# A change to a kernel

A Trainium2 kernel in raw Bass. Each change is traced through the code before it is run; then its result is given, and at the end why.

## The inputs

From the reference program:

~~~python
D_MODEL = 1024
BATCH = 1
SEQ = 1024
DEPTH = 1
DEC_BATCH = 1
DEC_SEQ = 64
PAST_LEN = 512
CHUNK = 64
EPS = 1e-6
SSD_HEADS = 8
SSD_HEAD_DIM = 64
SSD_INNER = SSD_HEADS * SSD_HEAD_DIM
SSD_GROUPS = 2
SSD_STATE = 64
CONV_W = 4
CONV_CH = SSD_INNER + 2 * SSD_GROUPS * SSD_STATE
FOX_HEADS = 4
FOX_HEAD_DIM = 64
FOX_INNER = FOX_HEADS * FOX_HEAD_DIM
FOX_BLOCK = 128
MLP_GROUPS = 4
MLP_GROUP_DIM = 64
MLP_INNER = MLP_GROUPS * MLP_GROUP_DIM
MLP_CHUNK = 128
D_MIX = SSD_INNER + FOX_INNER + MLP_INNER
PROJ_SIZES = (SSD_INNER, CONV_CH, SSD_HEADS, FOX_INNER, FOX_INNER, FOX_INNER, FOX_HEADS, MLP_INNER, MLP_INNER)
D_PROJ = SSD_INNER + CONV_CH + SSD_HEADS + 3 * FOX_INNER + FOX_HEADS + 2 * MLP_INNER
PEER_HEADS = 8
PEER_KEYS = 128
PEER_EXPERTS = PEER_KEYS * PEER_KEYS
PEER_D_KEY = 256
PEER_TOPK = 16
PEER_BLOCK = 256
kernel_name = "hymba_ssd_fox_chunkmlp_peer_stream_step"
~~~

The reference program's inputs, by name, type and shape:

~~~text
x_prompt: float32 [1, 1024, 1024]
x_sample: float32 [1, 64, 1024]
c_prompt: float32 [1, 1024]
c_sample: float32 [1, 1024]
cache_fox_k: float32 [1, 1, 512, 4, 64]
cache_fox_v: float32 [1, 1, 512, 4, 64]
cache_fox_logf: float32 [1, 1, 512, 4]
state_ssm: float32 [1, 1, 8, 64, 64]
state_conv: float32 [1, 1, 3, 768]
norm1_g: float32 [1, 1024]
norm2_g: float32 [1, 1024]
w_ada: float32 [1, 1024, 6144]
b_ada: float32 [1, 6144]
w_in: float32 [1, 1024, 2572]
conv_w: float32 [1, 4, 768]
conv_b: float32 [1, 768]
dt_bias: float32 [1, 8]
a_log: float32 [1, 8]
d_skip: float32 [1, 8]
ssd_norm_g: float32 [1, 512]
q_norm_g: float32 [1, 64]
k_norm_g: float32 [1, 64]
fgate_b: float32 [1, 4]
w_s: float32 [1, 4, 128, 128]
b_s: float32 [1, 4, 128]
w_out: float32 [1, 1024, 1024]
peer_wq: float32 [1, 1024, 2048]
peer_keys: float32 [1, 8, 2, 128, 128]
peer_u: float32 [1, 16384, 1024]
peer_v: float32 [1, 16384, 1024]
~~~

## The kernel

This version passes the check below. Parts that the changes do not touch are left out, as marked.

~~~python
from contextlib import ExitStack
import concourse.bass as bass
from concourse import mybir
F32 = mybir.dt.float32
U32 = mybir.dt.uint32
ALU = mybir.AluOpType
ACT = mybir.ActivationFunctionType
X = mybir.AxisListType.X
P = 128
DM = 1024
KD = DM // P
SEQ, TS, PAST = 1024, 64, 512
NT = SEQ // P
# ... lines 14 to 18 left out
FH, FD = 4, 64
CB = 6 * KD
GONE = -1e30
AUG = 97
PH, PK, TK = 8, 128, 16
# ... lines 24 to 29 stand in the diff
S_BIAS, S_SIGN, S_ALOG, S_DSKIP, S_GSSD, S_GQ, S_GK, S_BS = 0, 12, 24, 32, 40, 552, 616, 680
class Chain:
    def __init__(self, eng, sem):
        self.eng, self.sem, self.base, self.n = eng, sem, 0, 0
    def __call__(self, ins):
# ... lines 35 to 39 left out
class Steps:
    def __init__(self, eng, sem):
        self.eng, self.sem, self.n = eng, sem, 0
    def mark(self, ins):
        ins.then_inc(self.sem, 1)
        self.n += 1
    def after(self):
        self.eng.wait_ge(self.sem, self.n)
def prev(eng, sem, value):
    if not isinstance(value, int) or value > 0:
        eng.wait_ge(sem, value)
def build(nc, a, o):
    with ExitStack() as ctx:
        sems = {}
        def sb(name, shape, dt=F32):
            return ctx.enter_context(nc.sbuf_tensor(name, shape, dt))
        def sem(name):
            if name not in sems:
                sems[name] = ctx.enter_context(nc.semaphore(name))
            return sems[name]
        bank = [ctx.enter_context(nc.psum_tensor(f"bank{i}", [P, 512], F32)) for i in range(8)]
        xmid = nc.dram_tensor("xmid", [SEQ + P, DM], F32).ap()
        ident, ones, upto, after = (sb(n, [P, P]) for n in ("ident", "ones", "upto", "after"))
        maskq = sb("maskq", [P, P])
        small = sb("small", [P, 684])
        modc = sb("modc", [P, CB, 2])
        gain1, gain2 = sb("gain1", [P, KD, 2]), sb("gain2", [P, KD, 2])
# ... lines 67 to 76 left out
        def sa(name, shape, dt=F32):
            return PA.enter_context(nc.sbuf_tensor(name, shape, dt))
        with PA:
# ... lines 80 to 129 left out
            T_OF = lambda n: TS if FIRST(n) else P
            AT_OF = lambda n: TS if FIRST(n) else 0
            HIST = lambda n: n - 1 if n else NPAST
# ... lines 133 to 137 left out
            def _(sp):
                sp.dma_start(xn[0:TS, :], a["x_sample"]).then_inc(sem("x_in"), 16)
# ... lines 140 to 146 left out
                for dst, src in ((badac[:, :], a["b_ada"]), (n1c[:, :], a["norm1"]), (n2c[:, :], a["norm2"]),
# ... lines 148 to 150 left out
                    sp.dma_start(dst, src).then_inc(s_smallin, 16)
# ... lines 152 to 165 left out
                def stores(n, T, kd, vd, fdst, xrow, xsrc, xnext):
                    prev(sp, sem("xmid_ready"), n)
# ... lines 168 to 185 left out
                sp.dma_start(o["mlpv"], vn[0:TS, :]).then_inc(sem("vn_stored"), 16)
# ... lines 187 to 191 left out
                for t in range(NT):
                    rows = slice(t * P, t * P + P)
                    stores(t + 1, P, o["kp"][rows, :], o["vp"][rows, :], o["fp"][rows, :], xmid[rows, :], a["x_prompt"][rows, :], a["x_prompt"][t * P + P:t * P + 2 * P, :] if t < NT - 1 else None)
                sp.wait_ge(sem("state"), NT + 1)
                for g in range(G):
                    sp.dma_start(o["ssm_p"][64 * g:64 * g + 64, :], st[64 * g:64 * g + 64, 256 * g:256 * g + 256]).then_inc(sem("state_stored"), 16)
                sp.wait_ge(sem("conv_hist"), NT + 1)
# ... lines 199 to 202 left out
            def _(pool):
                pool.memset(hT[:, :, TS:P], 0.0).then_inc(sem("silc_clear"), 1)
# ... lines 205 to 208 left out
                for tile, cmp, fill, step, chan in ((ident, ALU.not_equal, 1.0, -1, 1), (upto, ALU.is_ge, 0.0, 1, -1), (after, ALU.is_gt, 0.0, -1, 1),
                                                    (maskq, ALU.is_ge, GONE, -1, 1)):
                    last = pool.affine_select(out=tile[:, :], in_=tile[:, :], pattern=[[step, P]], compare_op=cmp, fill=fill, base=0, channel_multiplier=chan)
# ... lines 212 to 241 left out
            def _(pe):
# ... lines 243 to 288 left out
                def tile(n):
                    T, HT, last = T_OF(n), HIST(n), n == NT
# ... lines 291 to 310 left out
                    for together in ((vfd, um_), (qk, z_)) if FIRST(n) else ((vfd,), (qk,), (z_,), (um_,)):
                        for k in range(KD):
                            for i, (bk, col, w, name) in enumerate(together):
                                at = TS * i
# ... lines 315 to 369 left out
                    pe.wait_ge(sem("M"), n + 1)
# ... lines 371 to 397 left out
                    def weigh(h):
                        pe.wait_ge(sem("pT_exp"), KEYS_BEFORE(n) + (HB(n) + 1) * (h + 1))
                        probs, own = ((pT, pT[:, 8, :]), (pT2, pown))[h % 2]
# ... lines 401 to 422 left out
                    for half in range(2):
                        pe.wait_ge(sem("mixT"), 2 * n + half + 1)
                        for c, k in [(c, k) for k in range(4 * half, 4 * half + 4) for c in range(2)] if FIRST(n) else [(c, k) for c in range(2) for k in range(4 * half, 4 * half + 4)]:
                            at = AT_OF(n) * c
# ... lines 427 to 431 left out
            def _(act):
# ... lines 433 to 460 left out
                def tile(n):
                    T, HT, last = T_OF(n), HIST(n), n == NT
# ... lines 463 to 542 left out
            def _(dve):
# ... lines 544 to 551 left out
                def modulated(bk, at, half, gain, nrm, gain_at):
                    hs = slice(24 * half, 24 * half + 24)
# ... lines 554 to 564 left out
                def x_gained(n):
# ... lines 566 to 568 left out
                    prev(dve, sem("um_mm"), n)
# ... lines 570 to 575 left out
                for i in range(2 * KD):
                    if i >= 2:
                        dve.wait_ge(sem("gate_row"), i - 1)
                    dve.tensor_scalar(diag[:, i % 2, :], ident[:, :], modc[:, 16 + i % KD, i // KD:i // KD + 1], None, ALU.mult).then_inc(sem("diag"), 1)
# ... lines 580 to 589 left out
                for j in range(NPAST):
# ... lines 591 to 595 left out
                    dve.tensor_tensor(fcar[:, :], fcar[:, :], bank[5][:, 8:8 + FH], ALU.add).then_inc(sem("past_sum_used"), 1)
                    dve.wait_ge(sem("past_sum_used"), j + 1)
                def tile(n):
                    T, HT, last = T_OF(n), HIST(n), n == NT
# ... lines 600 to 602 left out
                    prev(dve, sem("state_mm"), n)
                    for tap in range(4):
                        for b in range(NB):
                            if tap == 0:
                                ins = dve.tensor_scalar(xc[:, b, 0:T], xbc[:, b, 0:T], cwc[:, b, 0:1], cbc[:, b:b + 1], ALU.mult, ALU.add)
                            else:
                                ins = dve.scalar_tensor_tensor(xc[:, b, 0:T], xbc[:, b, tap:tap + T], cwc[:, b, tap:tap + 1], xc[:, b, 0:T], ALU.mult, ALU.add)
# ... lines 610 to 617 left out
                    prev(dve, sem("v_stored"), n * 16)
# ... lines 619 to 624 left out
                    prev(dve, sem("f_stored"), n * 16)
# ... lines 626 to 628 left out
                    prev(dve, sem("out_mm"), n)
# ... lines 630 to 632 left out
                    dve.tensor_reduce(qs[0:T, :], sq[0:T, :].rearrange("p (h d) -> p h d", d=FD), X, ALU.add).then_inc(sem("qk_sum"), 1)
                    dve.wait_ge(sem("qk_rstd"), n + 1)
                    prev(dve, sem("k_stored"), n * 16)
                    for dst, at, gcol in ((qa, 0, S_GQ), (ka, 4, S_GK)):
# ... lines 637 to 639 left out
                        ins = dve.tensor_tensor(d, d, bc(small[0:T, gcol:gcol + FD].rearrange("p (h d) -> p h d", h=1), [T, FH, FD]), ALU.mult)
# ... lines 641 to 650 left out
                    dve.tensor_tensor(fcar[:, :], fcar[:, :], bank[7][:, 400:404], ALU.add).then_inc(sem("sums_used"), 1)
                    dve.wait_ge(sem("xtok_mm"), n + 1)
                    prev(dve, sem("state_mm"), n)
                    dve.tensor_copy(xtok[0:T, 0:384], bank[0][0:T, 0:384])
                    then(dve.tensor_copy(xtok[0:T, 384:640], bank[1][0:T, 0:256]))
                    for g in range(G):
                        ins = dve.tensor_tensor(cbm[0:T, g, 0:T], bank[g][0:T, 384:384 + T], upto[0:T, 0:T], ALU.mult)
# ... lines 658 to 666 left out
                    for g in range(G):
                        ins = dve.tensor_tensor(e4[:, g], e4[:, g], bc(cbm[0:T, g:g + 1, 0:T], [T, 4, T]), ALU.mult)
                    ins.then_inc(sem("M"), 1)
# ... lines 670 to 677 left out
                    prev(dve, sem("hist_max"), HIST_BEFORE(n + 1))
# ... lines 679 to 689 left out
                    prev(dve, sem("mlp_mm"), n)
                    then(dve.tensor_tensor(vn[0:T, :], cen[0:T, :], cen[0:T, :], ALU.mult))
                    dve.tensor_reduce(var[0:T, :], g3(vn[0:T, :]), X, ALU.add).then_inc(sem("v_var"), 1)
# ... lines 693 to 701 left out
                    for g in range(G):
                        r, c = slice(64 * g, 64 * g + 64), slice(256 * g, 256 * g + 256)
                        ins = dve.tensor_tensor(h3(st[r, c]), h3(st[r, c]), bc(cdec[r, 4 * g:4 * g + 4].rearrange("p (h d) -> p h d", d=1), [64, 4, HD]), ALU.mult)
                    then(ins)
                    for g in range(G):
                        r, c = slice(64 * g, 64 * g + 64), slice(256 * g, 256 * g + 256)
                        ins = dve.tensor_tensor(st[r, c], st[r, c], bank[4][r, c], ALU.add)
                    ins.then_inc(sem("state"), 1)
                    prev(dve, sem("xmid_stored"), n * 16)
# ... lines 711 to 727 left out
                    for c in range(2):
                        part = slice(AT_OF(n) * c, AT_OF(n) * c + T)
                        ins = dve.tensor_tensor(mix[0:T, 512 * c:512 * c + 512], bank[4 + c][part, :], g1row[part, ci, 512 * c:512 * c + 512], ALU.mult)
                    then(ins)
                    dve.tensor_tensor(mix[0:T, :], mix[0:T, :], xt[0:T, :], ALU.add).then_inc(sem("xmid_ready"), 1)
# ... lines 733 to 737 left out
                then(dve.memset(fcar[:, :], 0.0))
                for n in range(1, NT + 1):
                    tile(n)
        with ExitStack() as PB:
            def sp_(name, shape, dt=F32):
# ... lines 743 to 766 stand in the diff
            block = PB.enter_context(nc.Block())
# ... lines 768 to 777 stand in the diff
            FOLDS = (0, 1, 2, 3, 8, 9, 10, 11, 4, 5, 6, 7, 12, 13, 14, 15)
            NF = len(FOLDS) // 2
            SUM_BANK = lambda n: 0 if n % 2 else 6
            FINISH_AT = 3
            SECOND_HALF = 2 * TK // BATCH
# ... lines 783 to 789 stand in the diff
            @block.sync
            def _(sp):
                for half in (slice(0, TS), slice(TS, P)):
                    sp.dma_start(xs[0][half, :], xmid[SEQ:SEQ + TS, :]).then_inc(sem("xm_in"), 16)
                sp.wait_ge(sem("xmid_stored"), 16 * (NT + 1))
# ... lines 795 to 801 stand in the diff
                            cols = slice(512 * c, 512 * c + 512)
                            sp.wait_ge(sem("y_last"), c + 1)
                            sp.dma_start(o["yp"][(n - 1) * P:n * P, cols], yout[:, cols]).then_inc(sem("y_stored"), 16)
                        continue
                    sp.wait_ge(sem("y_ready"), n + 1)
                    if n + 2 <= NT:
                        sp.dma_start(xs[n % 2][:, :], xmid[(n + 1) * P:(n + 2) * P, :]).then_inc(sem("xm_in"), 16)
                    if n:
                        sp.dma_start(o["yp"][(n - 1) * P:n * P, :], yout[:, :]).then_inc(sem("y_stored"), 16)
                    else:
                        for c in range(2):
                            sp.dma_start(o["ys"][:, 512 * c:512 * c + 512], yout[TS * c:TS * c + TS, 512 * c:512 * c + 512]).then_inc(sem("y_stored"), 16)
                sp.wait_ge(sem("y_stored"), 16 * (NT + 3))
            @block.gpsimd
            def _(pool):
                pool.iota(iota[:, :], [[1, TK]], base=0, channel_multiplier=0, allow_small_or_imprecise_dtypes=True).then_inc(sem("iota"), 1)
                for n in range(NT + 1):
                    for k in range(SLOTS(n)):
                        if k == 0 or n == 0 and k == 2 * TK:
                            pool.wait_ge(sem("routed"), n + 2 if n else k // (2 * TK) + 1)
# ... lines 822 to 828 stand in the diff
                    pe.wait_ge(sem("diag2"), i + 1)
                    if i >= 8 and i % 4 == 0:
                        pe.wait_ge(sem("row2_read"), i // 4 - 1)
# ... lines 832 to 841 stand in the diff
                        if stage == AT_S[0]:
                            pe.wait_ge(sem("h2T"), n + 1)
                        mm = pe.matmul(bank[2 + c][:, :], h2T[:, k, 0:P], wk[:, k, 512 * c:512 * c + 512], start=(k == 0), stop=(k == KD - 1))
# ... lines 845 to 867 stand in the diff
                    i, b = FOLDS[at], 2 * (at % 2)
                    if at >= 2:
                        pe.wait_ge(sem("folded"), at - 1)
                        pe.wait_ge(sem("folded_dve"), min(at - 1, NF))
                    for k in range(KD):
                        mm = pe.matmul(bank[b + k // 4][:, (k % 4) * P:(k % 4 + 1) * P], wqT[:, i, k * P:(k + 1) * P], cand[:, i * PK:(i + 1) * PK], start=True, stop=True)
                    mm.then_inc(sem("fold"), 1)
                def sample_scores(half):
                    pe.wait_ge(sem("folded"), NF * (half + 1))
                    if half:
                        pe.wait_ge(sem("s_copied"), 2)
                    for k in range(KD):
                        for c in range(2):
                            q, part = 2 * c + half, slice(TS * c, TS * c + TS)
                            mm = pe.matmul(bank[4 + c][part, :], h2T[:, k, part], wk[:, k, 512 * q:512 * q + 512], start=(k == 0), stop=(k == KD - 1), tile_position=(0, TS * c))
                            if k == KD - 1:
                                mm.then_inc(sem("s_mm"), 1)
                for at in range(NF):
# ... lines 886 to 916 stand in the diff
            @block.scalar
            def _(act):
                own = Steps(act, sem("act_steps"))
# ... lines 920 to 928 stand in the diff
                        act.activation(rs2[:, :], rs2[:, :], ACT.Exp, scale=-0.5).then_inc(sem("rs2"), 1)
# ... lines 930 to 937 stand in the diff
                        act.wait_ge(sem("s_mm"), n * 4 + c + 1)
                        act.wait_ge(sem("routed"), n + 1)
# ... lines 940 to 953 stand in the diff
                    for k in ks:
                        ins = act.activation(wt[:, k:k + 1], ge[:, k:k + 1], ACT.Copy, scale=gates[:, k:k + 1])
# ... lines 956 to 962 stand in the diff
                    for c in range(1 if at < NF else 2):
                        ins = act.activation(wk[:, 4 * c:4 * c + 4, i * PK:(i + 1) * PK], bank[b + c][:, :].rearrange("p (k n) -> p k n", k=4), ACT.Copy)
                    ins.then_inc(sem("folded"), 1)
                def sample_copied(half):
                    for c in range(2):
                        part = slice(TS * c, TS * c + TS)
                        act.wait_ge(sem("s_mm"), 2 * half + c + 1)
                        act.activation(s[part, 512 * half:512 * half + 512], bank[4 + c][part, :], ACT.Copy).then_inc(sem("s_copied"), 1)
# ... lines 971 to 977 stand in the diff
                for at in range(2, NF):
                    folded(at)
                act.wait_ge(sem("h2T_mm"), 1)
                for k in range(4, KD):
                    ins = act.activation(h2T[:, k, :], bank[7][:, (k - 4) * P:(k - 3) * P], ACT.Identity, scale=gain2[:, k, 1:2], bias=modc[:, 24 + k, 1:2])
# ... lines 983 to 1004 stand in the diff
                            for stage in stages(n, j):
                                front(n + 1, stage)
            @block.vector
            def _(dve):
# ... lines 1009 to 1027 stand in the diff
                    for i in rows_of:
                        seg = work[:, i * width:(i + 1) * width]
                        if step in (0, 3):
                            ins = dve.max(v[:, i, half], seg)
                        elif step in (1, 4):
                            ins = dve.max_index(ix[:, i, half], v[:, i, half], seg)
                        else:
                            ins = dve.match_replace(seg, v[:, i, half], seg, 2 * GONE)
                    own.mark(ins)
                def pairs(c):
                    hs = slice(2 * c, 2 * c + 2)
                    of = lambda i: tv[:, 4 * c:4 * c + 4].rearrange("p (h i) a -> p h i a", i=2)[:, :, i, :]
                    own.after()
# ... lines 1041 to 1043 left out
                def where(c):
                    hs = slice(2 * c, 2 * c + 2)
# ... lines 1046 to 1051 left out
                def looked_up(c, i, step):
                    hs, at, e = slice(2 * c, 2 * c + 2), (af, bf)[i], (e1, e2)[i]
                    part = s[:, 512 * c:512 * c + 512]
                    s4 = part.rearrange("p (h a b) -> p h a b", h=2, a=TK)
                    own.after()
                    if step == 0:
                        ins = dve.tensor_tensor(part.rearrange("p (a b) -> p a b", b=TK), at[:, hs].rearrange("p h k -> p (h k)").unsqueeze(2).broadcast_to([P, 2 * TK, TK]),
                                                iota[:, :].unsqueeze(1).broadcast_to([P, 2 * TK, TK]), ALU.is_equal)
                    elif step == 1:
                        ins = dve.tensor_tensor(s4, s4, tf[:, 4 * c:4 * c + 4].rearrange("p (h i) a -> p h i a", i=2)[:, :, i, :].unsqueeze(2).broadcast_to([P, 2, TK, TK]), ALU.mult)
# ... lines 1062 to 1064 left out
                def search(n, c, step):
                    rows4, heads2 = range(4 * c, 4 * c + 4), range(2 * c, 2 * c + 2)
                    if step == 0:
                        dve.wait_ge(sem("s_copied"), n * 4 + c + 1 if n else 2 * c + 2)
# ... lines 1069 to 1076 left out
                    else:
                        for half in (2 * step - 11, 2 * step - 10):
                            own.after()
                            top16((bs, bp), cand, heads2, TK * TK, half)
                def tail(c, step, last):
                    if step == 0:
                        where(c)
                    if last and step < 2:
                        for part in range(3):
                            looked_up(c, step, part)
                    elif not last:
                        if step < 3:
                            looked_up(c, 0, step)
                        elif step == 3:
                            looked_up(c, 1, 0)
                            looked_up(c, 1, 1)
# ... lines 1093 to 1118 stand in the diff
                            tail(c, step - 8, c == 3)
                        if 0 <= step < 8:
                            search(n, c, step)
                    if stage == AT_INDEX:
                        chosen(n, slice(0, PH))
                    if stage == AT_GATES:
                        gated(n, slice(0, PH), n + 2)
# ... lines 1126 to 1141 stand in the diff
                        dve.tensor_tensor(yout[:, :], yout[:, :], xs[n % 2][:, :], ALU.add).then_inc(sem("y_ready"), 1)
                    else:
                        for c in range(2):
                            part, cols = slice(TS * c, TS * c + TS), slice(512 * c, 512 * c + 512)
                            ins = dve.tensor_tensor(yout[part, cols], yout[part, cols], xs[0][part, cols], ALU.add)
                        ins.then_inc(sem("y_ready"), 1)
                def sample_second(j):
# ... lines 1149 to 1152 left out
                    if j == LAST_INDEX:
                        chosen(0, slice(2, 4))
                    if j == LAST_GATES:
                        gated(0, slice(2, 4), 2)
                for step in range(8):
                    search(0, 0, step)
                tail(0, 0, True)
# ... lines 1160 to 1166 stand in the diff
                        if n and j == FINISH_AT:
                            finish(n - 1)
# ... lines 1169 to 1175 stand in the diff
                dve.wait_ge(sem("y_stored"), NT * 16 + 16)
# ... lines 1177 to 1183 stand in the diff
    import numpy as np
    import concourse.bacc as bacc
    from concourse.bass_utils import run_bass_kernel_spmd
    w = {k: np.asarray(v)[0] if k not in ("x_prompt", "x_sample", "c_prompt", "c_sample") else np.asarray(v) for k, v in x.items()}
    fold = lambda v: v.reshape(-1, P).T
    sizes = (SI, 768, H, 256, 256, 256, FH, 256, 256)
    z, xbc, dt, q, k, v, f, u, vm = np.split(w["w_in"], np.cumsum(sizes)[:-1], axis=1)
    one, zero = np.ones(1, np.float32), np.zeros(1, np.float32)
# ... lines 1192 to 1217 left out
    heads = lambda s: s.reshape(1, 1, -1, FH, FD)
    return (g["yp"][None], g["ys"][None], heads(g["kp"]), heads(g["vp"]), g["fp"][None, None], ssm(g["ssm_p"]), conv(g["conv_p"]),
            heads(g["ks"]), heads(g["vs"]), g["fs"][None, None], ssm(g["ssm_s"]), conv(g["conv_s"]), g["mlpv"][None, None])
~~~

## The check

Each version is built for the chip and then run in the instruction-level simulator with its race detector on. The run must end, and the outputs must be finite and agree with the reference within bounds. A version can fail by a data race, a semaphore race, a deadlock, NaN or inf, wrong values, a read of memory that it has not written, or a refusal by the build. The simulator fills memory that was never written with NaN and refuses most reads of bytes that still belong to an earlier tile.

## Change 1, to the kernel above

~~~diff
--- before.py
+++ after.py
@@ -24,6 +24,7 @@
 NSLOT = PH * TK
 RING = 8
 BATCH = 2
+GT = 32
 C_XBC, C_Z, C_QK, C_UM, C_VFD = 0, 768, 1280, 1792, 2304
 DPROJ = 2572
 N_VFD = 268
@@ -743,24 +744,26 @@
                 return PB.enter_context(nc.sbuf_tensor(name, shape, dt))
             ring = shared[:, 0:RING * 2 * DM].rearrange("p (a n) -> p a n", a=RING)
             wk = sp_("wk", [P, KD, 2 * PH * PK])
-            rows = sp_("rows", [P, 4, DM])
+            rows = sp_("rows", [P, 2, DM])
             s, cand = shared[:, RING * 2 * DM + N_KEYS:RING * 2 * DM + 2 * N_KEYS], keysT
             xs = [sp_("x_even", [P, DM]), sp_("x_odd", [P, DM])]
-            h2s = [sp_("h2_even", [P, DM]), sp_("h2_odd", [P, DM])]
+            xh = sp_("xh", [P, DM])
+            h2p = sp_("h2p", [P, 4, DM])
             h2T = sp_("h2T", [P, KD, P])
-            dg = sp_("dg", [P, RING, P])
+            dg = sp_("dg", [P, RING, GT])
             yout = sp_("yout", [P, DM])
-            GAIN, SHIFT, GATE_S, GATE_P = range(4)
-            rowdiag = lambda i: (xs[1], yout, h2s[1])[i // KD][:, P * (i % KD):P * (i % KD) + P] if i < 3 * KD else dg[:, i % KD, :]
+            GATE_S, GATE_P = range(2)
+            rowdiag = lambda i: (xs[1], yout)[i // KD][:, P * (i % KD):P * (i % KD) + P]
             iota = sp_("iota", [P, TK])
-            twice = sp_("twice", [P, TS])
+            four = sp_("four", [P, GT])
             tv, tf = sp_("tv", [P, 2 * PH, TK]), sp_("tf", [P, 2 * PH, TK])
             ti = sp_("ti", [P, 2 * PH, TK], U32)
             bs = sp_("bs", [P, PH, TK])
-            gks = [sp_("gk_even", [P, PH, TK]), sp_("gk_odd", [P, PH, TK])]
+            gk = sp_("gk", [P, PH, TK])
+            gps = [sp_("gp_even", [P, NSLOT]), sp_("gp_odd", [P, NSLOT])]
             bp, bpa, bpb = (sp_(m, [P, PH, TK], U32) for m in ("bp", "bpa", "bpb"))
             af, bf, e1, e2 = (sp_(m, [P, PH, TK]) for m in ("af", "bf", "e1", "e2"))
-            eidxs = [sp_("eidx_even", [P, PH, TK], U32), sp_("eidx_odd", [P, PH, TK], U32)]
+            eidxs = [sp_("eidx_even", [P, NSLOT], U32), sp_("eidx_odd", [P, NSLOT], U32)]
             dots, ge, wt = sp_("dots", [P, NSLOT]), sp_("ge", [P, NSLOT]), sp_("wt", [P, NSLOT])
             gsum = sp_("gsum", [P, PH])
             ss2, rs2 = sp_("ss2", [P, 1]), sp_("rs2", [P, 1])
@@ -768,10 +771,21 @@
             TB = lambda n: P if n else TS
             SLOTS = lambda n: NSLOT if n else NSLOT // 2
             BEFORE = lambda n: n * NSLOT - NSLOT // 2 if n else 0
-            heads = lambda n: PH if n else PH // 2
-            flat = lambda ap: ap.rearrange("p h k -> p (h k)")
+            GROUPS = lambda n: 4 if n else 2
+            ROWS_OF = lambda n, g, c: slice(GT * ((g + 2 * c) % 4), GT * ((g + 2 * c) % 4) + GT)
+            BACK_BEFORE = lambda n: 4 * n - 2 if n else 0
+            BACK = lambda n: (0, 1, 2, 3) if n > 1 else (2, 3, 0, 1)
+            def packed(ap, n, s, g):
+                if n:
+                    return ap[GT * s:GT * s + GT, :].rearrange("p (h j g) -> p h j g", h=PH, g=4)[:, :, :, g]
+                return ap[GT * s:GT * s + GT, 0:NSLOT // 2].rearrange("p (h j g) -> p h j g", h=PH // 2, g=2)[:, :, :, g]
+            def by_token(ap, n, s, g, hs):
+                if n:
+                    return ap[GT * g:GT * g + GT, hs, :].rearrange("p h (j s) -> p h j s", s=4)[:, :, :, s]
+                at = TS * (s // 2) + GT * g
+                return ap[at:at + GT, hs, :].rearrange("p h (j s) -> p h j s", s=2)[:, :, :, s % 2]
             NSTAGE = NSLOT // BATCH
-            AT_SQUARE, AT_H2, AT_SHIFT, AT_TURN, AT_TURNED = 6, 8, 9, 10, 11
+            AT_SQUARE, AT_H2, AT_TURN, AT_TURNED = 6, 8, 10, 11
             AT_S, AT_COPY = range(12, 44), (21, 29, 37, 45)
             SEARCH, PER_QUARTER = 22, 8
             AT_INDEX, AT_EXP, AT_GATES = 56, 58, 59
@@ -783,7 +797,7 @@
             LAST_INDEX, LAST_EXP, LAST_GATES = 9, 10, 11
             def row_source(i):
                 r, k = divmod(i, KD)
-                return (gain2[:, k, 0:1], modc[:, 24 + k, 0:1], modc[:, 40 + k, 1:2], modc[:, 40 + k, 0:1])[r]
+                return (modc[:, 40 + k, 1:2], modc[:, 40 + k, 0:1])[r]
             def stages(n, j):
                 m = NSTAGE * BATCH // SLOTS(n)
                 return range(j * m, (j + 1) * m)
@@ -795,7 +809,7 @@
                 sp.wait_ge(sem("state_stored"), 16 * 6)
                 for n in range(NT + 1):
                     if n == 0:
-                        sp.wait_ge(sem("row2"), 4 * KD)
+                        sp.wait_ge(sem("row2"), 2 * KD)
                         sp.dma_start(xs[1][:, :], xmid[0:P, :]).then_inc(sem("xm_in"), 16)
                     if n == NT:
                         for c in range(2):
@@ -822,7 +836,7 @@
                             pool.sem_inc(sem("pool_fence"), 1)
                         pool.wait_ge(sem("slot_free"), BEFORE(n) + k + 1)
                         pool.sem_inc(sem("pool_fence"), 1)
-                        pool.indirect_dma_start(ring[:, k % RING, :], None, a["uv"], bass.IndirectOffsetOnAxis(flat(eidxs[n % 2][:, :, :])[:, k:k + 1], 0)).then_inc(sem(f"landed{k % RING}"), 16)
+                        pool.indirect_dma_start(ring[:, k % RING, :], None, a["uv"], bass.IndirectOffsetOnAxis(eidxs[n % 2][:, k:k + 1], 0)).then_inc(sem(f"landed{k % RING}"), 16)
             @block.tensor
             def _(pe):
                 def row_part(i):
@@ -832,10 +846,11 @@
                     pe.matmul(bank[6 + (i // 4) % 2][:, P * (i % 4):P * (i % 4) + P], ones[:, :], rowdiag(i), start=True, stop=True).then_inc(sem("row2"), 1)
                 def front(n, stage):
                     if stage == AT_TURN:
-                        pe.wait_ge(sem("h2"), n + 1)
-                        prev(pe, sem("s_copied"), n * 4)
+                        pe.wait_ge(sem("x_normed"), n + 1)
+                        pe.wait_ge(sem("s_copied"), n * 4)
+                        pe.wait_ge(sem("h2p"), BACK_BEFORE(n))
                         for k in range(KD):
-                            mm = pe.transpose(bank[4 + k // 4][:, (k % 4) * P:(k % 4) * P + P], h2s[n % 2][:, k * P:(k + 1) * P], ident[:, :])
+                            mm = pe.transpose(bank[4 + k // 4][:, (k % 4) * P:(k % 4) * P + P], xh[:, k * P:(k + 1) * P], ident[:, :])
                         mm.then_inc(sem("h2T_mm"), 1)
                     if stage in AT_S:
                         c, k = divmod(AT_S.index(stage), KD)
@@ -845,23 +860,24 @@
                         if k == KD - 1:
                             mm.then_inc(sem("s_mm"), 1)
                 def peer(n, j):
-                    T = TB(n)
                     if j == 0:
                         prev(pe, sem("sum_read"), n - 1)
-                    for k in range(j * BATCH, (j + 1) * BATCH):
-                        pe.wait_ge(sem("dg"), BEFORE(n) + k + 1)
-                        for c in range(2):
-                            at = 0 if n else TS * c
-                            mm = pe.matmul(bank[SUM_BANK(n) + c][at:at + T, :], dg[:, k % RING, 0:T], ring[:, k % RING, DM + 512 * c:DM + 512 * c + 512],
-                                           start=(k == 0), stop=(k == SLOTS(n) - 1), tile_position=(0, at))
-                        mm.then_inc(sem("slot_free"), 1)
-                def last_sums():
-                    ks = range(NSLOT - BATCH, NSLOT)
-                    pe.wait_ge(sem("dg"), BEFORE(NT) + NSLOT)
+                    ks, last = range(j * BATCH, (j + 1) * BATCH), (n, j) == (NT, NSTAGE - 1)
+                    pe.wait_ge(sem("dg"), BEFORE(n) + ks[-1] + 1)
                     for c in range(2):
                         for k in ks:
-                            mm = pe.matmul(bank[SUM_BANK(NT) + c][:, :], dg[:, k % RING, :], ring[:, k % RING, DM + 512 * c:DM + 512 * c + 512], start=False, stop=(k == NSLOT - 1))
-                        mm.then_inc(sem("last_sum"), 1)
+                            at = ROWS_OF(n, k % GROUPS(n), c)
+                            mm = pe.matmul(bank[SUM_BANK(n) + c][at, :], dg[:, k % RING, :], ring[:, k % RING, DM + 512 * c:DM + 512 * c + 512],
+                                           start=(k < GROUPS(n)), stop=(k >= SLOTS(n) - GROUPS(n)), tile_position=(0, at.start))
+                            if c and not last:
+                                mm.then_inc(sem("slot_free"), 1)
+                        if last:
+                            mm.then_inc(sem("last_sum"), 1)
+                def turned_back(n, i, b):
+                    g = BACK(n)[i] if n else i
+                    for k in range(KD):
+                        mm = pe.matmul(bank[b + k // 4][:, (k % 4) * P:(k % 4) * P + P], h2T[:, k, GT * g:GT * g + GT].unsqueeze(1).broadcast_to([P, 4, GT]), ident[:, :], start=True, stop=True)
+                    mm.then_inc(sem("h2p_mm"), 1)
                 pe.wait_ge(sem("keys_in"), 16)
                 pe.wait_ge(sem("wq_in"), 16)
                 def fold(at):
@@ -886,31 +902,38 @@
                     fold(at)
                 pe.wait_ge(sem("x_normed"), 1)
                 for k in range(KD):
-                    mm = pe.transpose(bank[6 + k // 4][:, (k % 4) * P:(k % 4) * P + P], h2s[0][:, k * P:(k + 1) * P], ident[:, :])
+                    mm = pe.transpose(bank[6 + k // 4][:, (k % 4) * P:(k % 4) * P + P], xh[:, k * P:(k + 1) * P], ident[:, :])
                 mm.then_inc(sem("h2T_mm"), 1)
                 fold(NF)
                 pe.wait_ge(sem("folded_dve"), NF)
                 pe.wait_ge(sem("h2T"), 1)
                 pe.wait_ge(sem("h2T_low"), 1)
                 sample_scores(0)
-                for k in range(KD):
-                    mm = pe.transpose(bank[6 + k // 4][:, (k % 4) * P:(k % 4) * P + P], h2T[:, k, :], ident[:, :])
-                mm.then_inc(sem("h2_back"), 1)
+                turned_back(0, 0, 6)
                 for at in range(NF + 1, 2 * NF):
                     fold(at)
+                    if at == NF + 3:
+                        pe.wait_ge(sem("h2p"), 1)
+                        turned_back(0, 1, 6)
                 pe.wait_ge(sem("folded"), 2 * NF)
                 pe.sem_inc(sem("slot_free"), RING)
                 sample_scores(1)
-                pe.wait_ge(sem("h2"), 1)
-                for i in range(4 * KD):
+                pe.wait_ge(sem("h2p"), 2)
+                for i in range(2 * KD):
                     row_part(i)
-                pe.wait_ge(sem("row2_read"), 8)
+                pe.wait_ge(sem("row2_read"), 4)
                 for n in range(NT + 1):
-                    for j in range(SLOTS(n) // BATCH):
-                        if n == NT and j == NSLOT // BATCH - 1:
-                            last_sums()
-                        else:
-                            peer(n, j)
+                    final = SLOTS(n) // BATCH - 1
+                    for j in range(final + 1):
+                        if n < NT and j == final - 1:
+                            pe.wait_ge(sem("s_copied"), 4 * n + 8)
+                            turned_back(n + 1, 0, 2)
+                            turned_back(n + 1, 1, 4)
+                        peer(n, j)
+                        if n < NT and j == final - 1:
+                            for i in range(2, 4):
+                                pe.wait_ge(sem("h2p"), BACK_BEFORE(n + 1) + i - 1)
+                                turned_back(n + 1, i, 2 * i - 2)
                         if n < NT:
                             for stage in stages(n, j):
                                 front(n + 1, stage)
@@ -920,9 +943,8 @@
                 def front(n, stage):
                     if stage == AT_SQUARE:
                         act.wait_ge(sem("xm_in"), 16 * n + 32)
-                        if n >= 2:
-                            act.wait_ge(sem("dots"), (BEFORE(n - 2) + SLOTS(n - 2)) // BATCH)
-                        own.mark(act.activation(h2s[n % 2][:, :], xs[n % 2][:, :], ACT.Square, accum_out=ss2[:, :]))
+                        prev(act, sem("h2T_mm"), n)
+                        own.mark(act.activation(xh[:, :], xs[n % 2][:, :], ACT.Square, accum_out=ss2[:, :]))
                         own.after()
                         own.mark(act.activation(rs2[:, :], ss2[:, :], ACT.Ln, scale=1.0 / DM, bias=EPS))
                         own.after()
@@ -930,8 +952,9 @@
                     if stage == AT_TURNED:
                         act.wait_ge(sem("h2T_mm"), n + 1)
                         act.wait_ge(sem("s_mm"), n * 4)
-                        for c in range(2):
-                            ins = act.activation(h2T[:, 4 * c:4 * c + 4, 0:P], bank[4 + c][:, :].rearrange("p (j n) -> p j n", j=4), ACT.Copy)
+                        act.wait_ge(sem("h2p_mm"), BACK_BEFORE(n))
+                        for k in range(KD):
+                            ins = act.activation(h2T[:, k, :], bank[4 + k // 4][:, (k % 4) * P:(k % 4) * P + P], ACT.Identity, scale=gain2[:, k, 0:1], bias=modc[:, 24 + k, 0:1])
                         ins.then_inc(sem("h2T"), 1)
                     if stage in AT_COPY:
                         c = AT_COPY.index(stage)
@@ -940,14 +963,20 @@
                         act.activation(s[:, 512 * c:512 * c + 512], bank[2 + c][:, :], ACT.Copy).then_inc(sem("s_copied"), 1)
                     if stage == AT_EXP:
                         act.wait_ge(sem("best"), n + 2)
-                        act.activation(gks[n % 2][:, :, :], gks[n % 2][:, :, :], ACT.Exp).then_inc(sem("gk_exp"), 1)
+                        act.activation(gk[:, :, :], gk[:, :, :], ACT.Exp).then_inc(sem("gk_exp"), 1)
+                def turned_back(n, i, b):
+                    g = BACK(n)[i] if n else i
+                    act.wait_ge(sem("h2p_mm"), BACK_BEFORE(n) + i + 1)
+                    for c in range(2):
+                        ins = act.activation(h2p[:, g, 512 * c:512 * c + 512], bank[b + c][:, :], ACT.Copy)
+                    ins.then_inc(sem("h2p"), 1)
                 def peer(n, j):
-                    T = TB(n)
-                    token = ident if n else twice
-                    gates = flat(gks[n % 2][:, :, :])
+                    gates = gps[n % 2]
                     ks = range(j * BATCH, (j + 1) * BATCH)
                     if j == 0 or n == 0 and j == SECOND_HALF:
                         act.wait_ge(sem("gates"), n + 2 if n else j // SECOND_HALF + 1)
+                    if n == 0 and j == 0:
+                        act.wait_ge(sem("four"), 1)
                     act.wait_ge(sem("dots"), BEFORE(n) // BATCH + j + 1)
                     own.mark(act.activation(ge[:, ks[0]:ks[-1] + 1], dots[:, ks[0]:ks[-1] + 1], ACT.Gelu_apprx_tanh))
                     own.after()
@@ -956,7 +985,7 @@
                     own.mark(ins)
                     own.after()
                     for k in ks:
-                        act.activation(dg[:, k % RING, 0:T], token[:, 0:T], ACT.Copy, scale=wt[:, k:k + 1]).then_inc(sem("dg"), 1)
+                        act.activation(dg[:, k % RING, :], four[:, :], ACT.Copy, scale=wt[:, k:k + 1]).then_inc(sem("dg"), 1)
                 def folded(at):
                     i, b = FOLDS[at], 2 * (at % 2)
                     act.wait_ge(sem("fold"), at + 1)
@@ -971,7 +1000,7 @@
                 def sample_exp(half):
                     hs = slice(2 * half, 2 * half + 2)
                     act.wait_ge(sem("best"), half + 1)
-                    act.activation(gks[0][:, hs, :], gks[0][:, hs, :], ACT.Exp).then_inc(sem("gk_exp"), 1)
+                    act.activation(gk[:, hs, :], gk[:, hs, :], ACT.Exp).then_inc(sem("gk_exp"), 1)
                 folded(0)
                 folded(1)
                 front(0, AT_SQUARE)
@@ -983,22 +1012,27 @@
                 ins.then_inc(sem("h2T"), 1)
                 folded(NF)
                 sample_copied(0)
-                act.wait_ge(sem("h2_back"), 1)
-                for c in range(2):
-                    ins = act.activation(h2s[0][:, 512 * c:512 * c + 512], bank[6 + c][:, :], ACT.Copy)
-                ins.then_inc(sem("h2"), 1)
+                turned_back(0, 0, 6)
                 for at in range(NF + 1, 2 * NF):
                     folded(at)
+                    if at == NF + 3:
+                        turned_back(0, 1, 6)
                 sample_exp(0)
                 sample_copied(1)
                 act.wait_ge(sem("xmid_stored"), 16 * (NT + 1))
                 act.wait_ge(sem("state_stored"), 16 * 6)
-                for i in range(0, 4 * KD, 4):
+                for i in range(0, 2 * KD, 4):
                     act.wait_ge(sem("row2"), i + 4)
                     act.activation(rows[:, i // KD, P * (i % KD):P * (i % KD) + 512], bank[6 + (i // 4) % 2][:, :], ACT.Copy).then_inc(sem("row2_read"), 1)
                 for n in range(NT + 1):
-                    for j in range(SLOTS(n) // BATCH):
+                    final = SLOTS(n) // BATCH - 1
+                    for j in range(final + 1):
                         peer(n, j)
+                        if n < NT and j >= final - 1:
+                            if n == 0 or j == final - 1:
+                                act.wait_ge(sem("dots"), BEFORE(n) // BATCH + j + 1)
+                            for i in (0, 1) if j == final - 1 else (2, 3):
+                                turned_back(n + 1, i, 2 + 2 * (i % 2))
                         if n == 0 and j == LAST_EXP:
                             sample_exp(1)
                         if n < NT:
@@ -1009,19 +1043,25 @@
                 own = Steps(dve, sem("dve_steps"))
                 for at in range(NF):
                     i, b = FOLDS[at], 2 * (at % 2)
-                    for d in range(4 * at, 4 * at + 4):
+                    for d in range(2 * at, 2 * at + 2):
                         dve.tensor_scalar(rowdiag(d), ident[:, :], row_source(d), None, ALU.mult).then_inc(sem("diag2"), 1)
                     dve.wait_ge(sem("fold"), at + 1)
                     dve.tensor_copy(wk[:, 4:8, i * PK:(i + 1) * PK], bank[b + 1][:, :].rearrange("p (k n) -> p k n", k=4)).then_inc(sem("folded_dve"), 1)
                     if at == NF - 2:
                         dve.wait_ge(sem("rs2"), 1)
-                        dve.tensor_scalar(h2s[0][:, :], xs[0][:, :], rs2[:, 0:1], None, ALU.mult).then_inc(sem("x_normed"), 1)
+                        dve.tensor_scalar(xh[:, :], xs[0][:, :], rs2[:, 0:1], None, ALU.mult).then_inc(sem("x_normed"), 1)
                 dve.wait_ge(sem("h2T_mm"), 1)
                 for k in range(4):
                     ins = dve.tensor_scalar(h2T[:, k, :], bank[6][:, k * P:(k + 1) * P], gain2[:, k, 1:2], modc[:, 24 + k, 1:2], ALU.mult, ALU.add)
                 ins.then_inc(sem("h2T_low"), 1)
                 dve.wait_ge(sem("iota"), 1)
-                own.mark(dve.tensor_tensor(twice[:, :], ident[:, 0:TS], ident[:, TS:P], ALU.add))
+                own.mark(dve.tensor_tensor(four[:, :], ident[:, 0:GT], ident[:, GT:2 * GT], ALU.add))
+                for b in range(2, 4):
+                    own.after()
+                    ins = dve.tensor_tensor(four[:, :], four[:, :], ident[:, GT * b:GT * b + GT], ALU.add)
+                    if b == 2:
+                        own.mark(ins)
+                ins.then_inc(sem("four"), 1)
                 def top16(vals, work, rows_of, width, step):
                     v, ix = vals
                     half = slice(0, 8) if step < 3 else slice(8, 16)
@@ -1093,26 +1133,29 @@
                         else:
                             looked_up(c, 1, 2)
                 def chosen(n, hs):
-                    gk, nh = gks[n % 2], hs.stop - hs.start
+                    nh = hs.stop - hs.start
                     own.after()
-                    dve.scalar_tensor_tensor(eidxs[n % 2][:, hs], e1[:, hs], float(PK), e2[:, hs], ALU.mult, ALU.add).then_inc(sem("routed"), 1)
+                    for s_ in range(4):
+                        for g in range(GROUPS(n)):
+                            ins = dve.scalar_tensor_tensor(packed(eidxs[n % 2], n, s_, g)[:, hs], by_token(e1, n, s_, g, hs), float(PK), by_token(e2, n, s_, g, hs), ALU.mult, ALU.add)
+                    ins.then_inc(sem("routed"), 1)
                     dve.tensor_tensor(gk[:, hs], bs[:, hs], bs[:, hs, 0:1].broadcast_to([P, nh, TK]), ALU.subtract).then_inc(sem("best"), 1)
                 def gated(n, hs, times):
-                    gk, nh = gks[n % 2], hs.stop - hs.start
                     dve.wait_ge(sem("gk_exp"), times)
                     own.mark(dve.tensor_reduce(gsum[:, hs], gk[:, hs], X, ALU.add))
                     own.after()
                     own.mark(dve.reciprocal(gsum[:, hs], gsum[:, hs]))
                     own.after()
-                    dve.tensor_tensor(gk[:, hs], gk[:, hs], gsum[:, hs].unsqueeze(2).broadcast_to([P, nh, TK]), ALU.mult).then_inc(sem("gates"), 1)
+                    for s_ in range(4):
+                        for g in range(GROUPS(n)):
+                            src = by_token(gk, n, s_, g, hs)
+                            at = (TS * (s_ // 2) if n == 0 else 0) + GT * g
+                            ins = dve.tensor_tensor(packed(gps[n % 2], n, s_, g)[:, hs], src, gsum[at:at + GT, hs].unsqueeze(2).broadcast_to(src.shape), ALU.mult)
+                    ins.then_inc(sem("gates"), 1)
                 def front(n, stage):
-                    h2, gk = h2s[n % 2], gks[n % 2]
                     if stage == AT_H2:
                         dve.wait_ge(sem("rs2"), n + 1)
-                        own.mark(dve.scalar_tensor_tensor(h2[:, :], xs[n % 2][:, :], rs2[:, 0:1], rows[:, GAIN, :], ALU.mult, ALU.mult))
-                    if stage == AT_SHIFT:
-                        own.after()
-                        dve.tensor_tensor(h2[:, :], h2[:, :], rows[:, SHIFT, :], ALU.add).then_inc(sem("h2"), 1)
+                        dve.tensor_scalar(xh[:, :], xs[n % 2][:, :], rs2[:, 0:1], None, ALU.mult).then_inc(sem("x_normed"), 1)
                     for c in range(4):
                         step = stage - SEARCH - PER_QUARTER * c
                         if 8 <= step < 13:
@@ -1126,16 +1169,30 @@
                 def peer(n, j):
                     for k in range(j * BATCH, (j + 1) * BATCH):
                         sl = k % RING
+                        g = k % GROUPS(n)
+                        if k < GROUPS(n):
+                            dve.wait_ge(sem("h2p"), BACK_BEFORE(n) + BACK(n).index(g) + 1 if n else g + 1)
                         dve.wait_ge(sem(f"landed{sl}"), (BEFORE(n) // RING + k // RING + 1) * 16)
-                        ins = dve.tensor_tensor_reduce(ring[:, sl, 0:DM], ring[:, sl, 0:DM], h2s[n % 2][:, :], 1.0, 0.0, ALU.mult, ALU.add, dots[:, k:k + 1])
+                        ins = dve.tensor_tensor_reduce(ring[:, sl, 0:DM], ring[:, sl, 0:DM], h2p[:, g, :], 1.0, 0.0, ALU.mult, ALU.add, dots[:, k:k + 1])
                     ins.then_inc(sem("dots"), 1)
+                def weighted(n, c):
+                    cols = slice(512 * c, 512 * c + 512)
+                    for half in range(2):
+                        rd, wr = slice(TS * half, TS * half + TS), slice(TS * (half ^ c), TS * (half ^ c) + TS)
+                        if n and c:
+                            ins = dve.tensor_tensor(yout[wr, cols], bank[SUM_BANK(n) + c][rd, :], rows[rd, GATE_P, cols], ALU.mult)
+                    if n and c == 0:
+                        ins = dve.tensor_tensor(yout[:, cols], bank[SUM_BANK(n)][:, :], rows[:, GATE_P, cols], ALU.mult)
+                    if n == 0:
+                        part = slice(TS * c, TS * c + TS)
+                        ins = dve.tensor_tensor(yout[part, cols], bank[SUM_BANK(0) + c][part, :], rows[part, GATE_S, cols], ALU.mult)
+                    return ins
                 def finish(n):
                     dve.wait_ge(sem("slot_free"), BEFORE(n) + SLOTS(n) + RING)
                     if n:
                         dve.wait_ge(sem("y_stored"), n * 16 + 16)
                     for c in range(2):
-                        part, cols = slice(0 if n else TS * c, P if n else TS * c + TS), slice(512 * c, 512 * c + 512)
-                        ins = dve.tensor_tensor(yout[part, cols], bank[SUM_BANK(n) + c][part, :], rows[part, GATE_P if n else GATE_S, cols], ALU.mult)
+                        ins = weighted(n, c)
                     ins.then_inc(sem("sum_read"), 1)
                     dve.wait_ge(sem("sum_read"), n + 1)
                     if n:
@@ -1160,7 +1217,6 @@
                 tail(0, 1, True)
                 chosen(0, slice(0, 2))
                 gated(0, slice(0, 2), 1)
-                dve.wait_ge(sem("h2"), 1)
                 for n in range(NT + 1):
                     for j in range(SLOTS(n) // BATCH):
                         peer(n, j)
@@ -1169,7 +1225,7 @@
                         if n == 0 and j <= LAST_GATES:
                             sample_second(j)
                         if n == 0 and j == 4:
-                            dve.wait_ge(sem("row2_read"), 8)
+                            dve.wait_ge(sem("row2_read"), 4)
                         if n < NT:
                             for stage in stages(n, j):
                                 front(n + 1, stage)
@@ -1177,7 +1233,7 @@
                 for c in range(2):
                     cols = slice(512 * c, 512 * c + 512)
                     dve.wait_ge(sem("last_sum"), c + 1)
-                    own.mark(dve.tensor_tensor(yout[:, cols], bank[SUM_BANK(NT) + c][:, :], rows[:, GATE_P, cols], ALU.mult))
+                    own.mark(weighted(NT, c))
                     own.after()
                     dve.tensor_tensor(yout[:, cols], yout[:, cols], xs[NT % 2][:, cols], ALU.add).then_inc(sem("y_last"), 1)
 def kernel(**x):
~~~

### Trace

1. The hunks, in order.
- `GT = 32` is new.
- Tiles: `rows` goes from 4 to 2 rows; `h2s` is replaced by `xh` and `h2p` [P,4,DM]; `dg` becomes [P,8,32]; `four` replaces `twice`; `gk` is single; `gps` is double; `eidxs` is flat.
- Helpers: `GROUPS`, `ROWS_OF`, `BACK_BEFORE`, `BACK`, `packed`, `by_token`.
- `row_source` and the `row2` counts shrink to 16.
- Pool takes its index from the flat `eidxs`.
- PE: the turn reads `xh`, `peer` sums into 32-row quadrants, and `turned_back` uses banks 2 to 5 (6 and 7 at the start).
- ACT: gain and shift are applied at `h2T`, with new copies into `h2p`.
- DVE: `four`, packed indices and gates, `h2p` waits, `weighted`.

2. Does the packing agree on both sides? For n≥1, `packed` gives k = 16h+4j+g on partition block s, filled from tokens 32g..32g+31, element 4j+s. All 4x4 (s,g) pairs cover 128 partitions and 128 columns. For n=0, k = 16h+2j+g, taken from partitions 64(s//2)+32g, element 2j+s%2. `sample_scores` puts q=half on rows 0..63 and q=2+half on rows 64..127, so both head halves are included. Shapes are [32,nh,4] or [32,nh,8] on both sides. Both inputs of each new DVE instruction start in one quadrant. `gates` uses `gsum` at the same token rows. The layouts agree.

3. Is `h2p` the matching operand? The stationary operand repeats h2T columns 32g..32g+31 four times and the moving one is `ident`. Output row m is therefore token 32g+m%32, features of chunk k. Slot k uses `h2p[:, k%GROUPS]`, which matches partition 32s+r. Stationary size is 4x32=128 and output is 128 columns, eight matmuls over two banks. Each `start=True` touches disjoint columns and nothing accumulates across them.

4. Sums. `four[p,m]` is 1 where p%32==m: identity blocks 0+1, then 2, then 3, with `own.after()` before each in-place add. Its first read waits for `four` ≥ 1. Weights are K=128, M=32 at column 0, 32, 64 or 96. `start=(k < GROUPS(n))`: k=0..3 each open another quadrant. The Trainium skill's PSUM page says `first_mm` clears bits over the bank times the quadrants written, so groups in different quadrants of one bank stay independent. Each quadrant gets exactly one start.

5. Does c=1 return to the right tokens? `ROWS_OF` shifts by two blocks: bank rows 0..63 hold tokens 64..127. `weighted` reads half 0 and writes `yout[64:128]`, then the reverse. `rows` comes from a ones matmul, the same on all partitions. For n=0, c=1 lands on rows 64..127, which `part` reads. Correct.

6. Slot release. c is now the outer loop and `slot_free` rises at c=1, after c=0 of both slots. The final batch emits only `last_sum`, one per bank: k=127, c=0 ends bank 6 while bank 7 is still being written. The DVE waits `last_sum` ≥ c+1. `finish(7)` needs only tile 7's count.

7. `h2p` overwrites. Tile 1 uses BACK (2,3,0,1). At n=0, j=30, ACT writes groups 2 and 3, which tile 0 never reads. At j=31 it writes 0 and 1 after dots ≥ 32. At n=1, j=62 it writes groups 0 and 1, last read by k=124 and 125; ACT has waited for dots of j=62. At j=63, groups 2 and 3 follow the dots of j=63. Readers wait: tile 1, k=0 needs 2+2+1=5; tile 2, k=0 needs 6+0+1=7; tile 8, k=3 needs 30+4=34. These match the counts.

8. Banks 2 to 5. Before i=0 and 1, PE waits `s_copied` ≥ 4n+8: at n=0 that is 8 (4 sample plus 4 of tile 1), the last being stage 45 against j=30, stages 60 and 61. i=2 waits `h2p` BACK_BEFORE+1 for bank 2, i=3 waits +2 for bank 4. The next turn into 4 and 5 waits `h2p` ≥ 4n-2. Each rewrite has its reader's signal.

9. Could this cycle? ACT at final-1 finishes `peer`, then waits `h2p_mm` for i=0 and 1, which PE issued before its own `peer`. PE then waits the two `h2p`; ACT next needs only dots of the final batch before i=2 and 3. DVE blocks on `h2p` only in tile n+1, after issuing those dots. No cycle.

10. Start-up. Bank 6 and 7 transposes are read by DVE and ACT, and PE waits both `h2T` and `h2T_low` before `turned_back(0, 0, 6)`. After fold 11 it waits `h2p` ≥ 1; ACT did that copy before `folded(9)`. Fold 12 needs `folded` ≥ 11, available. `row_part` waits `h2p` ≥ 2; i=8 waits `row2_read` ≥ 1, i=12 waits ≥ 2. `diag2` reaches 8x2=16, and four reads finish before bank 6 sums begin. Sync reloads `xs[1]` after `row2` ≥ 16.

11. `xh` and `h2T` reuse. Square waits `h2T_mm` ≥ n, the DVE write waits `rs2`, and PE waits `x_normed` ≥ n+1. The `h2T` write waits `s_mm` ≥ 4n and `h2p_mm` ≥ BACK_BEFORE(n): 2 at n=1, 6 at n=2. Closed.

12. Single `gk`: `gated` waits `gk_exp` and reads before the next `chosen`, whose `own.after()` waits for a DVE instruction issued after those reads. `gps[n%2]` for tile n+2 is written at stage 59 of loop n+1, after `finish(n)` at j=3 has seen every slot of n released. Sample half two writes columns 32..63 while 0..31 are read. `eidxs` closes the same way.

13. Space. Changes are rows -8192, h2s to xh and h2p +12288, dg -3072, four -128, gates +512: +1408 bytes. Phase B tiles sum to 123112. The common part visible is `shared` at least 81920 plus 5808, giving 210840 of about 212992 (208 KiB). Lines 67 to 76 are left out, so up to about 2,000 bytes of other common tiles fit. This cannot be closed fully; it is a real residual risk.

14. Moved addresses. `xs`, `xh` and `h2p` now sit at other offsets over the freed first-phase tiles. `xs[0]`, the diagonals and `h2p` are written before ACT waits `xmid_stored` and `state_stored`. Which first-phase tile a last store still reads there is in left-out lines 80 to 129 and 199 to 202, so nothing printed shows an overlap.

15. Weighing. No printed line breaks a value, count or order. The riskiest new access is ACT overwriting `h2p` groups during the old tile's last two batches, closed by `act.wait_ge(sem("dots"), BEFORE(n) // BATCH + j + 1)`. Residual doubt is space and first-phase overlap. The forecast is a pass.

Verdict before the run: it passes the check (chance of passing: 72 in 100).

### Result

The version was refused by the build.

~~~text
AssertionError: matmul: the stationary operand (lhsT) lowers to [[1024, 128], [0, 4], [1, 32]], which must be a [K, M] pattern with exactly one free dimension (got 3 dims including the partition dim); slice or rearrange lhsT so its free dims merge (the compiler back end: "RHS AP can only have one free dimension")
  line 1269, in kernel: build(nc, a, o)
  line 840, in build: @block.tensor
  line 912, in _: turned_back(0, 0, 6)
  line 879, in turned_back: mm = pe.matmul(bank[b + k // 4][:, (k % 4) * P:(k % 4) * P + P], h2T[:, k, GT * g:GT * g + GT].unsqueeze(1).broadcast_to([P, 4, GT]), ident[:, :], start=True, stop=True)
~~~

## Trying a fix

The message says that the stationary operand lowers to `[[1024, 128], [0, 4], [1, 32]]`. The 1024 is the row of `h2T`, 8 chunks of 128 elements, over 128 partitions; `[0, 4]` is the repeat from `broadcast_to([P, 4, GT])`, and `[1, 32]` the tokens of one group. A repeat of step 0 cannot merge with a run of step 1, so two free dims remain where the build takes one. The change's new matmul in `turned_back` set this off; step 3 counted 4x32=128 columns but not the dims. A repair must still put the 32 tokens on all four partition blocks. Four matmuls with the plain slice as `lhsT`, one per 32-row output block, do so without another tile or another engine. The printed `dg` operand of `peer` already has one free dim of 32.

~~~diff
--- before.py
+++ after.py
@@ -877,5 +877,7 @@
                     g = BACK(n)[i] if n else i
                     for k in range(KD):
-                        mm = pe.matmul(bank[b + k // 4][:, (k % 4) * P:(k % 4) * P + P], h2T[:, k, GT * g:GT * g + GT].unsqueeze(1).broadcast_to([P, 4, GT]), ident[:, :], start=True, stop=True)
+                        for q in range(4):
+                            mm = pe.matmul(bank[b + k // 4][GT * q:GT * q + GT, (k % 4) * P:(k % 4) * P + P], h2T[:, k, GT * g:GT * g + GT], ident[:, :],
+                                           start=True, stop=True, tile_position=(0, GT * q))
                     mm.then_inc(sem("h2p_mm"), 1)
                 pe.wait_ge(sem("keys_in"), 16)
~~~

Each `lhsT` is now 128 partitions by one run of 32, and output row 32q+r still holds token 32g+r. `h2p_mm` rises once, on the last of 32 matmuls, which complete in program order, so every count stays. The new position (0, 96) matches an output at partition 96. The build had already passed the allocations, which eases step 13's doubt. What remains is a second fault in code never yet simulated, such as a strided write or a first-phase overlap. Chance of passing: 77 in 100.

The patched version failed with a data race.

~~~text
RaceCondition: Single-core race (core 0)
WRITE(x_even) without proper synchronization with prior op READ(xbc) that updates state_stored to 96, but this WRITE only waited on state_stored >= 48. Both are SDMA packets (numbered per (queue, engine) ring, over the whole run, in the order their producers registered them): prior is packets on HWDGE queue of SP (qSPDynamicHW) engines 0,1,2,3,4,5,6,7,8,9,10,11,12,13,14,15 (#94 on engine 0); current is packets on HWDGE queue of SP (qSPDynamicHW) engines 0,1,2,3,4,5,6,7,8,9,10,11,12,13,14,15 (#95 on engine 0): the two DMAs spray these bytes over their engines differently (or the simulator does  [cut]
[cut]
~~~

### A second try, on top of the first

The first fault is gone: the build took the four matmuls, and a race that it hid now shows. A DMA on SP's queue writes `x_even` while a store still reads `xbc`; it waited for `state_stored` 48, the read raises it to 96. The rest is cut. SP loads `xs[0]` before `sp.wait_ge(sem("state_stored"), 16 * 6)`. Counted from the end of `wk`, `rows` took 16384 bytes and only then came `x_even`; with `[P, 2, DM]` it starts at 8192, likely over `xbc`. Step 14 saw the move, not the overlap. `x_odd`, whose diagonals DVE writes as early, moved to 12288. Bytes 8192 to 16384 need a late tile: groups 2 and 3 of `h2p`, first written after ACT's waits. `yout` and `iota` return to 40960 and 45056 once `dg` follows `four`.

~~~diff
--- before.py
+++ after.py
@@ -746,10 +746,10 @@
             wk = sp_("wk", [P, KD, 2 * PH * PK])
             rows = sp_("rows", [P, 2, DM])
+            h2_late = sp_("h2_late", [P, 2, DM])
             s, cand = shared[:, RING * 2 * DM + N_KEYS:RING * 2 * DM + 2 * N_KEYS], keysT
             xs = [sp_("x_even", [P, DM]), sp_("x_odd", [P, DM])]
             xh = sp_("xh", [P, DM])
-            h2p = sp_("h2p", [P, 4, DM])
+            h2p = [sp_("h2_first", [P, 2, DM]), h2_late]
             h2T = sp_("h2T", [P, KD, P])
-            dg = sp_("dg", [P, RING, GT])
             yout = sp_("yout", [P, DM])
             GATE_S, GATE_P = range(2)
@@ -757,4 +757,5 @@
             iota = sp_("iota", [P, TK])
             four = sp_("four", [P, GT])
+            dg = sp_("dg", [P, RING, GT])
             tv, tf = sp_("tv", [P, 2 * PH, TK]), sp_("tf", [P, 2 * PH, TK])
             ti = sp_("ti", [P, 2 * PH, TK], U32)
@@ -971,5 +972,5 @@
                     act.wait_ge(sem("h2p_mm"), BACK_BEFORE(n) + i + 1)
                     for c in range(2):
-                        ins = act.activation(h2p[:, g, 512 * c:512 * c + 512], bank[b + c][:, :], ACT.Copy)
+                        ins = act.activation(h2p[g // 2][:, g % 2, 512 * c:512 * c + 512], bank[b + c][:, :], ACT.Copy)
                     ins.then_inc(sem("h2p"), 1)
                 def peer(n, j):
@@ -1176,5 +1177,5 @@
                             dve.wait_ge(sem("h2p"), BACK_BEFORE(n) + BACK(n).index(g) + 1 if n else g + 1)
                         dve.wait_ge(sem(f"landed{sl}"), (BEFORE(n) // RING + k // RING + 1) * 16)
-                        ins = dve.tensor_tensor_reduce(ring[:, sl, 0:DM], ring[:, sl, 0:DM], h2p[:, g, :], 1.0, 0.0, ALU.mult, ALU.add, dots[:, k:k + 1])
+                        ins = dve.tensor_tensor_reduce(ring[:, sl, 0:DM], ring[:, sl, 0:DM], h2p[g // 2][:, g % 2, :], 1.0, 0.0, ALU.mult, ALU.add, dots[:, k:k + 1])
                     ins.then_inc(sem("dots"), 1)
                 def weighted(n, c):
~~~

`x_even`, `x_odd`, `yout` and `iota` get back the offsets they had in the passing version, and `xh` lands where `h2_even` stood. The 8192 bytes before them are first written at n=0, j=30, after ACT's wait for 96. The total of bytes is unchanged. The argument assumes that tiles are placed in order of allocation. The small tiles from `tv` on stay 896 bytes or more above their old places, and the main loop has not yet run, so a further fault may show. Chance of passing: 76 in 100.

The patched version passed the check.

The pass confirms both parts together: the build takes the four slices, and no race is left in the check; the patched version was not run on a chip. It cures both faults and keeps every early start, at four times the matmuls in `turned_back`. No run tested moving `dg` alone. That `tiles are placed in order of allocation`, and what lay under the old offsets, were guesses at what is not printed. Moving SP's `state_stored` wait ahead of the `xs[0]` load would mend the reported pair, but give up that overlap.

## Why change 1 failed

The rule that decides the refusal, one free dimension for `lhsT`, comes from the message. Two free dims merge only if the outer step equals the inner step times the inner count, here 32, and a repeat has step 0. Before the change every printed stationary operand was a plain slice with a single run. The patched version makes the copies through the output instead; its four `start=True` writes fall in separate quadrants, which the Trainium skill's PSUM page calls independent.

The second fault has its own rule: a tile that takes over first-phase bytes may be written only once the stores that read those bytes are done. Within one ring a later write comes after an earlier read, but nothing is ordered across engines, and the two DMAs may spread these bytes differently. Only placement protected the early load before the change: the four-row `rows`, which ACT fills after its waits, stood in front of `x_even`.

On a chip. The build refuses this version, so no program exists and nothing reaches a chip.

The trace in hindsight. Step 3 failed first. It took the right total of columns as proof of a legal operand. It checked values, columns and accumulation, but never wrote the pattern as step and count pairs.

The other stationary operands in the printed PE code, such as `h2T[:, k, 0:P]`, `ones[:, :]` and `dg[:, k % RING, :]`, each have a single free run; this one alone was new in form.

Step 14 asked the right question and stopped too soon. It named the early writes and the left-out stores, then ended on "nothing printed shows an overlap". The printed allocations give how far each early tile moved, and the printed block shows SP loading `xs[0]` ahead of its waits. That was enough to name the early load as an access without a wait, and the first try's run found the race there.

Step 15 was wrong that no printed line breaks the version: the operand in `turned_back` is printed. It ranked the `h2p` overwrite as the riskiest new access, and kept the first-phase overlap only as a residual doubt. The doubt over space in step 13 is answered: the patched version has the same total of bytes and it built.

To carry over. When a change gives a matmul a broadcast or rearranged stationary operand, write its lowered [step, count] pairs and check that the free dims merge into one; a matching column total is not enough. When a change resizes a tile, recount the offsets behind it, and for each tile that is written before the last stores are awaited, either keep it on bytes those stores do not read or make its first write wait for them.
